# A change to a kernel

A Trainium2 kernel in Tile. Each change is traced through the code before it is run; then its result is given, and at the end why.

## The inputs

From the reference program:

~~~python
D_MODEL = 1024
BATCH = 1
SEQ = 256
DEPTH = 1
SB_HEADS = 8
SB_HEAD_DIM = 64
SB_WIDTH = SB_HEADS * SB_HEAD_DIM
SB_BLOCK = 128
GLA_HEADS = 4
GLA_DK = 64
GLA_DV = 128
GLA_KW = GLA_HEADS * GLA_DK
GLA_VW = GLA_HEADS * GLA_DV
GLA_RANK = 16
GLA_TAU = 16.0
GLA_CHUNK = 64
D_FF = 2816
CONV_WIDTH = 3
EPS = 1e-6
IN_SIZES = (SB_WIDTH, SB_WIDTH, SB_WIDTH,
            GLA_KW, GLA_KW, GLA_VW, GLA_VW,
            GLA_RANK,
            D_MODEL, D_MODEL)
IN_TOTAL = sum(IN_SIZES)
D_POOL = D_MODEL // 2
POOL_WINDOWS = (2, 4, 8, 16)
N_POOL_GROUPS = len(POOL_WINDOWS)
POOL_GROUP_DIM = D_POOL // N_POOL_GROUPS
V_HEAD_DIM = 64
N_HEADS = (D_MODEL // 2) // V_HEAD_DIM
D_ATTN = N_HEADS * V_HEAD_DIM
D_MIX = D_POOL + D_ATTN
QK_NOPE_DIM = 64
QK_ROPE_DIM = 32
QK_DIM = QK_NOPE_DIM + QK_ROPE_DIM
Q_LORA_RANK = D_MODEL // 4
KV_LORA_RANK = D_MODEL // 8
ROPE_THETA = 10000.0
Q_BLOCK = 128
D_IN_PROJ = D_POOL + Q_LORA_RANK + KV_LORA_RANK + QK_ROPE_DIM
N_EXPERTS = 32
def setup_inputs(seed=0):
    out = dict(first_inputs(seed))
    for name, value in second_inputs(seed + 1).items():
        if name != "x":
            out[name + "_2"] = value
    return out
def setup_inputs(seed=0):
    import zlib
    import numpy as np
    out = dict(_drawn_inputs(seed))
    spreads = {}
    factors = {'b_gate': 2.955, 'conv_b': 3.005, 'b_gate_up_2': 8.0, 'b_down_2': 8.0, 'b_router_2': 3.091}
    for name, (base, spread) in spreads.items():
        noise = np.random.default_rng([zlib.crc32(name.encode()), seed]).standard_normal(out[name].shape)
        drawn = base * np.exp(spread * noise) if base else spread * noise
        out[name] = __import__('jax').numpy.asarray(drawn.astype(out[name].dtype))
    for name, factor in factors.items():
        out[name] = (out[name] * factor).astype(out[name].dtype)
    return out
~~~

## The kernel

This version passes the check below. Parts that the changes do not touch are left out, as marked.

~~~python
from contextlib import ExitStack
import numpy as np
import concourse.bass as bass
import concourse.tile as tile
from concourse import mybir
F32 = mybir.dt.float32
F32R = mybir.dt.float32r
BF16 = mybir.dt.bfloat16
I32 = mybir.dt.int32
U32 = mybir.dt.uint32
AF = mybir.ActivationFunctionType
OP = mybir.AluOpType
AX = mybir.AxisListType
PSUM = bass.MemoryType.PSUM
PE = mybir.EngineType.PE
P = 128
T = 256
D = 1024
DC = 8
NF = 22
NE = 32
CAP = 64
EPS = 1e-6
NEG = -1.0e30
RING_A = 3
RING_B = 2
RING_C = 6
RING = RING_A + RING_B + RING_C
QSCALE = 96.0 ** -0.5
ALPHA = 1.702
LIMIT = 7.0
VEC = {}
# ... lines 33 to 38 left out
NVEC = _n
CST = {}
# ... lines 41 to 45 left out
NCST = _n
# ... lines 47 to 52 left out
TWO_PI = 6.283185307179586
MAGIC = 12582912.0
PI_LO = 3.1415925
TWO_PI_PARTS = (6.28125, 0.0019350051879882812, 3.0199159795074593e-07)
W_IN_ORDER = (("gqk", 1536), ("gv", 2048), ("sbq", 0), ("sbk", 512), ("sbv", 1024), ("gr", 2560),
# ... lines 58 to 61 left out
    def put(name, v):
        a, b = CST[name]
        c[:, a:b] = v
    put("suf", np.where(i[:, None] >= i[None, :], -1.0, 0.0))
    same = (i[:, None] // 64) == (i[None, :] // 64)
# ... lines 67 to 141 left out
def build(nc, tc, a, out, dump=lambda name, ap: None, upto=99):
    ctx = ExitStack()
    mm = nc.tensor.matmul
    act = nc.scalar.activation
    vtt = nc.vector.tensor_tensor
    vts = nc.vector.tensor_scalar
    stt = nc.vector.scalar_tensor_tensor
    with ctx:
        enter = ctx.enter_context
        enter(tc.manual_schedule(engines={PE, mybir.EngineType.SP}))
        cp = enter(tc.tile_pool(name="cp", bufs=1))
        ring = [enter(tc.tile_pool(name="ra", bufs=RING_A))] * RING_A
        aux = enter(tc.tile_pool(name="aux", bufs=4, space=PSUM))
        front = ExitStack()
        fenter = front.enter_context
        mmp = fenter(tc.tile_pool(name="mm", bufs=4, space=PSUM))
        hl = fenter(tc.tile_pool(name="hl", side="right", bufs=3))
        fc = fenter(tc.tile_pool(name="fc", side="right", bufs=1))
        rs = fenter(tc.tile_pool(name="rs", side="right", bufs=1))
        phase = ExitStack()
        ctx.push(phase)
        def table(name, after=None):
            phase.close()
            with tc.issue_after(after.ins) if after else ExitStack():
                pre = tc.keep_in_program_order(nc.scalar.preload_act_table_set(name))
            phase.enter_context(tc.issue_after(pre.ins if hasattr(pre, "ins") else pre))
        LNEXP = "natural_log_exp_and_others"
        table(LNEXP)
        def load(pool, name, shape, ap, rows=P):
            t = pool.tile(shape, F32, name=name)
            nc.sync.dma_start(out=t if rows == P else t[0:rows, :], in_=ap)
            return t
        def ring_tile():
            ring.append(ring.pop(0))
            return ring[-1].tile([P, 4096], F32, name="w")
        def wload(ap, n=4096):
            t = ring_tile()
            nc.sync.dma_start(out=t[:, :n], in_=ap)
            return t
        def eload(i):
            t = ring_tile()
            cuts = (0, 4096) if i < 6 * NE - 4 else (0, 2048, 4096) if i < 6 * NE - 1 else (0, 2048, 3072, 4096)
            for p, q in zip(cuts, cuts[1:]):
                nc.sync.dma_start(out=t[:, p:q], in_=a["wexp"][i // 6, i % 6, :, p:q])
            return t
        def bank(pool, name):
            return pool.tile([P, 512], F32, name=name)
        xs = ExitStack()
        xp = xs.enter_context(tc.tile_pool(name="xp", side="right", bufs=1))
        xT = xp.tile([P, DC, T], F32, name="xT")
# ... lines 192 to 200 left out
        def vec(name, j=0, n=1):
            s = VEC[name][0]
            return vecs[:, s + j:s + j + n]
        def const(name):
            s, e = CST[name]
            return cst[:, s:e]
        def const2(name):
            s, e = CS2[name]
            return cst2[:, s:e]
        ident = const2("ident")
        ones = cp.tile([P, P], F32, name="ones")
        nc.vector.memset(ones, 1.0)
        nones = fc.tile([P, P], F32, name="nones")
        nc.vector.memset(nones, -1.0)
        def rstd(ps, n, name, y=None):
            u = rs.tile([P, T], F32, name="rs_u")
            l = rs.tile([P, T], F32, name="rs_l")
            if y is None:
                y = rs.tile([P, T], F32, name=name)
# ... lines 220 to 227 left out
        def split(src, n, name="", pool=None):
            shape = [P, n]
            hi = (pool or hl).tile(shape, F32R, name=name + "hi")
            lo = (pool or hl).tile(shape, F32R, name=name + "lo")
            act(hi, src, AF.Copy)
            vtt(lo, src, hi[:].bitcast(F32), op=OP.subtract)
            return hi, lo
        def split3(src, k, n):
            hi = hl.tile([P, 1024], F32R, name="hi")
            lo = hl.tile([P, 1024], F32R, name="lo")
            hv = hi[:].rearrange("p (k n) -> p k n", k=k)
            lv = lo[:].rearrange("p (k n) -> p k n", k=k)
            act(hv, src, AF.Copy)
            vtt(lv, src, hv.bitcast(F32), op=OP.subtract)
            return hv, lv
        def unit_b(ps, hv, lv, xh, xl, nk, start=True, stop=True):
            for k in range(nk):
                mm(ps, hv[:, k, :], xh[:, k, :], start=start and k == 0, stop=False, skip_group_check=True)
                mm(ps, hv[:, k, :], xl[:, k, :], start=False, stop=False, skip_group_check=True)
            for k in range(nk):
                mm(ps, lv[:, k, :], xh[:, k, :], start=False, stop=stop and k == nk - 1, skip_group_check=True)
# ... lines 249 to 279 left out
        def run(gen):
            for _ in gen:
                pass
        def fill(gens, n):
            for _ in range(n):
                while gens:
                    try:
                        next(gens[0])
                        break
                    except StopIteration:
                        gens.pop(0)
        def colsum(sq, nk, ps, start=True, stop=True):
            for k in range(nk):
                mm(ps, ones, sq[:, k, :], start=start and k == 0, stop=stop and k == nk - 1, skip_group_check=True)
        sq = xp.tile([P, DC, T], F32, name="sq")
        xh = xp.tile([P, DC, T], F32R, name="xh")
        xl = xp.tile([P, DC, T], F32R, name="xl")
# ... lines 297 to 304 left out
        ap1 = ats.enter_context(tc.tile_pool(name="ap1", side="right", bufs=1))
        tp = ats.enter_context(tc.tile_pool(name="tp", side="right", bufs=2))
# ... lines 307 to 309 left out
        def s2():
            return ap1.tile([P, 512], F32, name="s2", bufs=3)
        wt = {}
        for j, (name, _) in enumerate(W_IN_ORDER):
            wt[name] = (lambda j=j: wload(a["win"][j].rearrange("p k n -> p (k n)")))
        gqk = ap1.tile([P, 4, T], F32, name="gqk")
        gq, gk = gqk[:, 0:2, :], gqk[:, 2:4, :]
        vv = ap1.tile([P, 4, 512], F32, name="vv")
        gv, sbv = vv[:, 0:2, :], vv[:, 2:4, :]
        qk = ap1.tile([P, 8, T], F32, name="qk")
        sbq, sbk = qk[:, 0:4, :], qk[:, 4:8, :]
        gr = ap1.tile([P, 4, T], F32, name="gr")
        gates = ap1.tile([P, 16, T], F32, name="gates")
        r0 = rs.tile([P, T], F32, name="r0")
        rcol = fc.tile([P, 2], F32, name="rcol")
        r0b = r0[:].unsqueeze(1).to_broadcast([P, 2, T])
        def ev_cols(dst, scale=None):
            def f(j, ps):
                o, i = dst[:, 2 * j:2 * j + 2, :], ps[:].rearrange("p (a t) -> p a t", a=2)
                if scale is None:
                    vtt(o, i, r0b, op=OP.mult)
                else:
                    stt(o, i, scale, r0b, op0=OP.mult, op1=OP.mult)
            return f
        def ev_gqk(j, ps):
            ev_cols((gq, gk)[j], (0.125, None)[j])(0, ps)
        def ev_rows(dst):
            def f(tt, ps):
                act(dst[:, tt, :], ps, AF.Copy, scale=rcol[:, tt:tt + 1])
            return f
        def later(f):
            yield from f()
# ... lines 342 to 349 left out
        wgs = tuple(ap1.tile([P, DC, 16], F32R, name=n) for n in ("wgh", "wgl"))
# ... lines 351 to 354 left out
        gaT = ap1.tile([16, T], F32, name="gaT")
        vtt(gaT, gaps[:16, :T], r0[0:16, :], op=OP.mult)
        rps = bank(aux, "aux")
        for tt in range(2):
# ... lines 359 to 373 left out
        for tt in range(2):
# ... lines 375 to 378 left out
        ls = ap1.tile([P, 2, 256], F32, name="ls")
        act(t1, aps, AF.Abs)
        act(t1, t1, AF.Exp, scale=-1.0)
# ... lines 382 to 390 left out
        cums = ap1.tile([P, 2, 4, 64], F32, name="ls")
# ... lines 392 to 394 left out
        qdki = ap1.tile([P, 4, T], F32, name="qdki")
        qd, ki = qdki[:, 0:2, :], qdki[:, 2:4, :]
        ke = ap1.tile([P, 2, T], F32, name="ke")
        fl = lambda t: (t if isinstance(t, bass.AP) else t[:]).rearrange("p k t -> p (k t)")
        dec = ap1.tile([P, 2, 4], F32, name="dec")
        act(e1, cumf, AF.Exp)
        vtt(fl(qd), fl(gq), e1, op=OP.mult)
        e2 = s2()
        act(e2, cumf, AF.Exp, scale=-1.0)
        vtt(fl(ki), fl(gk), e2, op=OP.mult)
# ... lines 405 to 409 left out
        vtt(fl(ke), fl(gk), e3, op=OP.mult)
        fill(fillers, 2)
        gm = ap1.tile([P, 1, 128], I32, name="gm")
        nc.vector.tensor_copy(gm[:, 0, :], const("glamask"))
        attT = ap1.tile([P, 2, 4, 128], F32, name="attT")
        nc.gpsimd.memset(attT, 0.0)
        kps = bank(aux, "aux")
        for tt in range(2):
# ... lines 418 to 428 left out
        ket = ap1.tile([P, 2, 2, 128], F32, name="ls")
# ... lines 430 to 445 left out
        S = ap1.tile([P, 3, 2, 128], F32, name="S")
# ... lines 447 to 452 left out
        og = [bank(aux, "aux") for _ in range(2)]
# ... lines 454 to 465 left out
        og_s = ap1.tile([P, 2, 2, T], F32, name="gqk")
        gsq = ap1.tile([P, 2, 512], F32, name="attT")
# ... lines 468 to 475 left out
        gl = ap1.tile([P, 2, 512], F32, name="qdki")
# ... lines 477 to 479 left out
        act(gl, gl, AF.Exp, scale=-0.5)
        vtt(gl[:].rearrange("p a b -> p (a b)"), gl[:].rearrange("p a b -> p (a b)"),
            og_s[:].rearrange("p a b t -> p (a b t)"), op=OP.mult)
        bmask = ap1.tile([P, 128], BF16, name="bmask")
        nc.vector.tensor_copy(bmask, const("sbmask"))
        bid = fc.tile([P, 128], BF16, name="bid")
        nc.vector.tensor_copy(bid, ident)
        sh = ap1.tile([P, 4, T], F32R, name="sh")
        sl = ap1.tile([P, 4, T], F32R, name="sl")
        fill(fillers, 5)
        def sb_z(h):
# ... lines 491 to 498 left out
            l = tp.tile([P, 512], F32, name="t1")[:, :384]
            sp = tp.tile([P, 512], F32, name="t2")[:, :384]
# ... lines 501 to 505 left out
        def sb_c(z, sp):
            suf = const("suf")
            mm(z[:, 0:256], suf, sp[:, 0:256], start=False, stop=False, skip_group_check=True)
            mm(z[:, 128:256], nones, sp[:, 256:384], start=False, stop=False, skip_group_check=True)
            mm(z[:, 256:384], suf, sp[:, 256:384], start=False, stop=True, skip_group_check=True)
            w = tp.tile([P, 512], F32, name="t3")[:, :384]
            act(w, z[:, :384], AF.Exp)
            return w
        def sb_o(h, w, ops):
            o = ops[(h % 2) * 64:(h % 2) * 64 + 64, 0:256]
            mm(o, sbv[:, 0, h * 64:(h + 1) * 64], w[:, 0:256], start=True, stop=False, skip_group_check=True)
            mm(o[:, 128:256], sbv[:, 1, h * 64:(h + 1) * 64], w[:, 256:384], start=False, stop=True,
               skip_group_check=True)
        def sb():
            for p in range(4):
                zz = [sb_z(2 * p + i) for i in range(2)]
                yield
                ww = [sb_c(*v) for v in zz]
                yield
                o = bank(mmp, "mm")
                for i in range(2):
                    sb_o(2 * p + i, ww[i], o)
                act(sh[:, p, :], o[:, :T], AF.Copy)
                vtt(sl[:, p, :], o[:, :T], sh[:, p, :].bitcast(F32), op=OP.subtract)
                yield
# ... lines 531 to 535 left out
        for i, _ in enumerate(sb()):
# ... lines 537 to 541 left out
        posi = ap1.tile([P, T], I32, name="posi")
        nc.gpsimd.dma_start(out=posi, in_=a["pos"].to_broadcast([P, T]))
        rope = const("rope")
        cs = fc.tile([P, T], F32, name="cs")
# ... lines 546 to 560 left out
        bg2 = fc.tile([P, 16], F32, name="bg2")
        vts(bg2, vec("b_gate", 0, 16), 0.5, None, op0=OP.mult)
        ghl = xp.tile([P, DC, T], F32R, name="sq")
# ... lines 564 to 576 left out
        yh = ap1.tile([P, DC, T], F32R, name="vv")
        yl = ap1.tile([P, DC, T], F32R, name="qk")
        wv = [w[:].rearrange("p (k n) -> p k n", k=4) for w in wb]
        for c2 in range(4):
# ... lines 581 to 588 left out
            ya = tp.tile([P, 512], F32, name="t1")
            yb = tp.tile([P, 512], F32, name="t2")
# ... lines 591 to 597 left out
        fh = xp.tile([P, DC, T], F32R, name="xh")
        flo = xp.tile([P, DC, T], F32R, name="xl")
        fg = xp.tile([P, DC, T], F32, name="sq")
# ... lines 601 to 603 left out
        def ev_out(t0):
            def f(j, ps):
# ... lines 606 to 610 left out
                q = tp.tile([P, 2, T], F32, name="t3")
# ... lines 612 to 621 left out
        def ffn_split(w, i):
            v = w[:].rearrange("p (k n) -> p k n", k=DC)
            return zip(*[split3(v[:, :, (2 * i + s) * 128:(2 * i + s + 1) * 128], DC, 128) for s in range(2)])
# ... lines 625 to 631 left out
        ring.extend([enter(tc.tile_pool(name="rb", side="left", bufs=RING_B))] * RING_B)
        tp = xs.enter_context(tc.tile_pool(name="fp", side="right", bufs=2))
        table("gelu_apprx_tanh_and_others")
        acc = [bank(aux, "aux") for _ in range(4)]
        apad = [tp.tile([P, T + 2], F32, name="apad%d" % i, bufs=1) for i in range(2)]
# ... lines 637 to 639 left out
        def ffn_pair(j, hv, lv):
# ... lines 641 to 645 left out
            g = tp.tile([P, T], F32, name="ffg")
            vtt(g, ps[:, T:2 * T], rf, op=OP.mult)
            b = tp.tile([P, T], F32, name="ffb")
# ... lines 649 to 653 left out
            hi = tp.tile([P, T], F32R, name="ffh", bufs=4)
            lo = tp.tile([P, T], F32R, name="ffl", bufs=4)
# ... lines 656 to 658 left out
        def ffn_out(k, hv, lv, cs=range(8), first=False, last=False):
            hi, lo = actq[k]
            for c in cs:
                o = acc[c // 2][:, (c % 2) * T:(c % 2 + 1) * T]
                w1 = hv[:, c * 128:(c + 1) * 128]
                w2 = lv[:, c * 128:(c + 1) * 128]
                mm(o, w1, hi, start=first and c % 2 == 0, stop=False, skip_group_check=True)
                mm(o, w1, lo, start=False, stop=False, skip_group_check=True)
                mm(o, w2, hi, start=False, stop=last, skip_group_check=True)
# ... lines 668 to 692 left out
        bX = enter(tc.tile_pool(name="bX", side="left", bufs=1))
        bx = ExitStack()
        b2x = bx.enter_context(tc.tile_pool(name="b2x", side="left", bufs=1))
        X = bX.tile([P, DC, T], F32, name="X")
        vh = b2x.tile([P, DC, T], F32R, name="vh")
        vl = b2x.tile([P, DC, T], F32R, name="vl")
        gfa = fc.tile([P, DC], F32, name="gfa")
# ... lines 700 to 708 left out
        for c2 in range(4):
            q = tp.tile([P, 2, 2, T], F32, name="nsq", bufs=2)
# ... lines 711 to 714 left out
            for i in range(2):
                q_ = tp.tile([P, T], F32, name=("ffh", "ffl")[i], bufs=4)
                vtt(q_, q[:, i, 0, :], q[:, i, 1, :], op=OP.add)
                sums.append(q_)
        y12 = b2x.tile([P, 2, T], F32, name="y12")
        r1, r12 = y12[:, 0, :], y12[:, 1, :]
        r12b = r12.unsqueeze(1).to_broadcast([P, 2, T])
        def norms():
# ... lines 723 to 726 left out
            u12 = tp.tile([P, 2, T], F32, name="u12", bufs=1)
            l12 = tp.tile([P, 2, T], F32, name="l12", bufs=1)
# ... lines 729 to 741 left out
        def ev_qkv(j, ps):
            if j == 0:
                vtt(qkv["qkl"][:, 0:2, :], ps[:].rearrange("p (a t) -> p a t", a=2), r12b, op=OP.mult)
            else:
                vtt(qkv["qkl"][:, 2, :], ps[:, 0:T], r12, op=OP.mult)
                vtt(qkv["kr"], ps[0:64, T:2 * T], r12[0:64, :], op=OP.mult)
# ... lines 748 to 751 left out
        b2 = front.enter_context(tc.tile_pool(name="b2", side="right", bufs=1))
# ... lines 753 to 759 left out
        wexp = [eload(i) for i in range(RING_A + RING_B - 2)]
        qkl = qkv["qkl"] = b2.tile([P, 3, T], F32, name="qkl")
        kr = qkv["kr"] = b2.tile([64, T], F32, name="kr")
        run(head)
        upad = b2.tile([P, 4, T + 16], F32, name="pa")
        nc.gpsimd.memset(upad[:, :, 0:16], 0.0)
        def ev_u(j, ps):
            vtt(upad[:, 2 * j:2 * j + 2, 16:], ps[:].rearrange("p (a t) -> p a t", a=2), r12b, op=OP.mult)
        ufill = [tile_b(w2s[1], DC, vh, vl, ev_u)]
        fill(ufill, 2)
        q2 = b2.tile([P, 3, T], F32, name="diff")
# ... lines 771 to 774 left out
        ra = b2.tile([P, 2, T], F32, name="pt", bufs=2)
        rb = b2.tile([P, 2, T], F32, name="pt", bufs=2)
# ... lines 777 to 779 left out
        act(rb, rb, AF.Exp, scale=-0.5)
# ... lines 781 to 790 left out
        ps = bank(mmp, "mm")
        mm(ps[64:128, 0:T], const("ksel")[0:64, :], kr, start=True, stop=True)
        krd = b2.tile([P, T], F32, name="krd")
        nc.vector.tensor_copy(krd[64:128, :], ps[64:128, 0:T])
        fill(ufill, 9)
        q4 = b2x.tile([P, 8, T], F32, name="vh")
        k4 = b2x.tile([P, 8, T], F32, name="vl")
        for i in range(2):
            nc.vector.tensor_copy(k4[64:128, 4 * i:4 * i + 4, :], krd[64:128, :].unsqueeze(1).to_broadcast([64, 4, T]))
        V = b2.tile([P, 2, 512], F32, name="V")
# ... lines 801 to 818 left out
        for tt in range(2):
# ... lines 820 to 822 left out
        sA = b2.tile([P, 4, T + 16], F32, name="pb")
        sB = b2.tile([P, 4, T + 16], F32, name="pc")
        W = T + 16
# ... lines 826 to 830 left out
        tmp = b2.tile([P, 4, 16], F32, name="ptmp")
        diff = b2.tile([P, 4, T], F32, name="diff")
        yp = b2.tile([P, 4, T], F32, name="pc")
# ... lines 834 to 839 left out
        q3 = b2.tile([P, 4, T], F32, name="pb")
        mh = b2.tile([P, DC, T], F32R, name="wq")
        ml = b2.tile([P, DC, T], F32R, name="ml")
# ... lines 843 to 864 left out
        bmla = b2.tile([P, 128], BF16, name="bmla")
        nc.vector.tensor_copy(bmla, const("mlamask"))
        def mla_s(h):
# ... lines 868 to 872 left out
            mx = b2.tile([P, 2], F32, name="mx", bufs=3)
# ... lines 874 to 876 left out
            pr = b2.tile([P, 384], F32, name="pr", bufs=3)
            sm = b2.tile([P, 2], F32, name="sm", bufs=3)
# ... lines 879 to 884 left out
        def mla_t(pr):
            ps = bank(mmp, "mm")
            for i in range(3):
                nc.tensor.transpose(ps[:, i * 128:(i + 1) * 128], pr[:, i * 128:(i + 1) * 128], ident)
            pt = b2.tile([P, 384], F32, name="pt", bufs=2)
            nc.scalar.copy(pt, ps[:, 0:384])
            return pt
        def mla_o(p, pts):
            ops = bank(mmp, "mm")
            for st_ in range(2):
                for i in range(2):
                    h = 2 * p + i
                    o = ops[i * 64:i * 64 + 64, 128 * st_:256]
                    mm(o, V[:, st_, h * 64:(h + 1) * 64], pts[i][:, 256 * st_:256 + 128 * st_], start=st_ == 0,
                       stop=st_ == 1, skip_group_check=True)
            act(q3[:, p, :], ops[:, 0:T], AF.Square)
            act(mh[:, 4 + p, :], ops[:, 0:T], AF.Copy, scale=vec("out_attn", p))
            stt(ml[:, 4 + p, :], ops[:, 0:T], vec("out_attn", p), mh[:, 4 + p, :].bitcast(F32),
                op0=OP.mult, op1=OP.subtract)
# ... lines 904 to 918 left out
        def out_part(half, ys, first):
            for k in range(4):
                kc = 4 * half + k
                hi, lo = split(wo2[half][:, k * 1024:(k + 1) * 1024], 1024)
                for tt in range(2):
                    s_ = slice(tt * 128, (tt + 1) * 128)
                    for nh in range(2):
                        n_ = slice(nh * 512, (nh + 1) * 512)
                        for part in range(3):
                            mm(ys[tt][nh], (mh, ml, mh)[part][:, kc, s_], (hi, hi, lo)[part][:, n_],
                               start=first and k == 0 and part == 0, stop=k == 3 and part == 2, skip_group_check=True)
                    yield
        def residual():
            for tt in range(2):
                for c in range(DC):
                    mm(yb[tt][c // 4][:, (c % 4) * 128:(c % 4 + 1) * 128], X[:, c, tt * 128:(tt + 1) * 128], ident,
                       start=c % 4 == 0, stop=False, skip_group_check=True)
                yield
        pm_ = pool_mix()
        hd = heads()
        res = residual()
        outp = [out_part(0, yb, False)]
        next(pm_)
        for step, _ in enumerate(hd):
# ... lines 943 to 947 left out
            if prs_done[0] and len(wexp) < RING_A + RING_B + 1:
                bx.close()
                ring[:0] = [enter(tc.tile_pool(name="rc", side="left", bufs=1))]
# ... lines 951 to 955 left out
        x2m = bX.tile([P, 2, D], F32, name="X")
        x2 = x2m
        for tt in range(2):
# ... lines 959 to 962 left out
        for _ in range(3):
            next(op1)
        sta = bank(mmp, "mm")
        for tt in range(2):
# ... lines 967 to 969 left out
        rt_ = b2.tile([P, 2], F32, name="rt_")
        vts(rt_, sta[:, 0:2], 1.0 / 512, EPS, op0=OP.mult, op1=OP.add)
        act(rt_, rt_, AF.Ln)
        act(rt_, rt_, AF.Exp, scale=-0.5)
        for tt in range(2):
# ... lines 975 to 979 left out
        ring[:0] = [enter(tc.tile_pool(name="rd", side="left", bufs=RING_C - 1))] * (RING_C - 1)
        mo = enter(tc.tile_pool(name="mo", side="right", bufs=1))
        rt = ExitStack()
        rp = rt.enter_context(tc.tile_pool(name="rp", side="right", bufs=1))
        pm = rt.enter_context(tc.tile_pool(name="pm", bufs=4, space=PSUM))
# ... lines 985 to 987 left out
        def token_rstd(name, src, junk):
            ss = mo.tile([P, 2, 2], F32, name="ss")
# ... lines 990 to 992 left out
            u = mo.tile([P, 2], F32, name="tr_u")
            l = mo.tile([P, 2], F32, name="tr_l")
            r = mo.tile([P, 2], F32, name=name)
# ... lines 996 to 1004 left out
        hT = rp.tile([P, 2, DC, 128], F32, name="hT")
        lps = bank(pm, "pm")
        for tt in range(2):
# ... lines 1008 to 1014 left out
        for tt in range(2):
# ... lines 1016 to 1018 left out
        for tt in range(2):
            for nh in range(2):
                mm(y[tt][nh], ident, x2m[:, tt, nh * 512:(nh + 1) * 512], start=True, stop=False, skip_group_check=True)
        rm = token_rstd("rm", lambda tt, nh: x2m[:, tt, nh * 512:(nh + 1) * 512],
                        rp.tile([P, 512], F32, name="junk"))
        lg = rp.tile([P, 2, NE], F32, name="lg")
        for tt in range(2):
            stt(lg[:, tt, :], lps[:, tt * NE:(tt + 1) * NE], rm[:, tt:tt + 1], br, op0=OP.mult, op1=OP.add)
        dump("lg", lg)
        mx = rp.tile([P, 2, 8], F32, name="rmx")
        ix = rp.tile([P, 2, 8], U32, name="rix")
        ixf = rp.tile([P, 2, 4], F32, name="rixf")
        g4 = rp.tile([P, 2, 4], F32, name="g4")
        gs = rp.tile([P, 2], F32, name="gs")
        for tt in range(2):
            nc.vector.max(mx[:, tt, :], lg[:, tt, :])
            nc.vector.max_index(ix[:, tt, :], mx[:, tt, :], lg[:, tt, :])
            vts(g4[:, tt, :], mx[:, tt, 0:4], mx[:, tt, 0:1], None, op0=OP.subtract)
            act(g4[:, tt, :], g4[:, tt, :], AF.Exp, accum_out=gs[:, tt:tt + 1])
        nc.vector.reciprocal(gs, gs)
        nc.vector.tensor_copy(ixf, ix[:, :, 0:4])
        vtt(g4, g4, gs[:].unsqueeze(2).to_broadcast([P, 2, 4]), op=OP.mult)
        oh = rp.tile([P, 8, NE], F32, name="roh")
        og = rp.tile([P, 8, NE], F32, name="rog")
        flat8 = lambda t: t[:].rearrange("p a b -> p (a b)").unsqueeze(2).to_broadcast([P, 8, NE])
        vtt(oh, const2("iota32").unsqueeze(1).to_broadcast([P, 8, NE]), flat8(ixf), op=OP.is_equal)
        vtt(og, oh, flat8(g4), op=OP.mult)
        M = rp.tile([P, 2, NE], F32, name="M")
        G = mo.tile([P, 2, NE], F32, name="G")
        nc.vector.tensor_reduce(M, oh[:].rearrange("p (t k) e -> p t e k", t=2), axis=AX.X, op=OP.add)
        nc.vector.tensor_reduce(G, og[:].rearrange("p (t k) e -> p t e k", t=2), axis=AX.X, op=OP.add)
        ps = bank(pm, "pm")
        uex = const2("uex")
# ... lines 1052 to 1056 left out
        pos = mo.tile([P, 2, NE], F32, name="pos1")
        stt(pos[:].rearrange("p a e -> p (a e)"), ps[:, 0:64], 1.0, M[:].rearrange("p a e -> p (a e)"),
            op0=OP.add, op1=OP.mult)
        cf = mo.tile([1, 3, NE], F32, name="cf")
        over = mo.tile([1, 7], F32, name="over")
        word = mo.tile([1, 7], I32, name="word")
        for b in range(3):
            stt(cf[:, b, :], ps[0:1, 64:96], float((b + 1) * CAP), const2("pow2")[0:1, :], op0=OP.is_gt, op1=OP.mult)
        nc.vector.tensor_reduce(over[:, 0:6], cf[:].rearrange("p b (h e) -> p (b h) e", h=2), axis=AX.X, op=OP.add)
        vtt(over[:, 6:7], over[:, 0:1], over[:, 1:2], op=OP.add)
        nc.vector.tensor_copy(word, over)
        rt.close()
        wk = enter(tc.tile_pool(name="wk", side="right", bufs=1))
        pgu = enter(tc.tile_pool(name="pgu", bufs=1, space=PSUM))
        pg = enter(tc.tile_pool(name="pg", bufs=2, space=PSUM))
        iota = const2("iota")
        def onehots(es, scale, name, block=0, t=None):
            if t is None:
                t = wk.tile([P, 2, len(es) * CAP], F32, name=name)
            for i, e in enumerate(es):
                for tt in range(2):
                    nc.gpsimd.tensor_scalar(t[:, tt, i * CAP:(i + 1) * CAP], iota[:, block * CAP:(block + 1) * CAP],
                                            pos[:, tt, e:e + 1], scale(e, tt), op0=OP.is_equal, op1=OP.mult)
            return t
        def rcol(e, tt):
            return rm[:, tt:tt + 1]
        def gcol(e, tt):
            return G[:, tt, e:e + 1]
        def gather(xg, oh, n, part):
            per = 512 // n
            ps = bank(pg, "tr")
            for j in range(per):
                for tt in range(2):
                    c = part * per + j
                    mm(ps[:, j * n:(j + 1) * n], x2m[:, tt, c * 128:(c + 1) * 128], oh[:, tt, :], start=tt == 0,
                       stop=tt == 1)
            cs_ = slice(part * per, (part + 1) * per)
            vtt(xg[:, cs_, :], ps[:].rearrange("p (a b) -> p a b", a=per),
                gf2[:, cs_].unsqueeze(2).to_broadcast([P, per, n]), op=OP.mult)
        def scatter(og, ot):
            ops = bank(pg, "tr")
            for tt in range(2):
                nc.tensor.transpose(ops[:, tt * 128:(tt + 1) * 128], og[:, tt, :], ident)
            nc.scalar.copy(ot, ops[:, 0:T])
        def hidden(e, xg, wg, wu, um):
            gu = [bank(pgu, "g"), bank(pgu, "u")]
            for i, ws in enumerate((wg, wu)):
                for hf in range(2):
                    q = 32 * (2 * i + hf)
                    mm(gu[i][hf * 64:hf * 64 + 64, :], ident[q:q + 32, q + e:q + e + 1].to_broadcast([32, CAP]),
                       bgu[q:q + 32, :], start=True, stop=False, skip_group_check=True)
                for k in range(DC):
                    for hf in range(2):
                        mm(gu[i][hf * 64:hf * 64 + 64, :], xg[:, k, :],
                           ws[k // 4][:, (k % 4) * D + hf * 512:(k % 4) * D + (hf + 1) * 512],
                           start=False, stop=k == DC - 1, skip_group_check=True)
                t = wk.tile([P, 512], F32, name="sg")
                if i == 0:
                    vts(um, gu[0], LIMIT, None, op0=OP.min)
                    act(t, um, AF.Sigmoid, scale=ALPHA)
                    vtt(um, um, t, op=OP.mult)
                else:
                    vts(t, gu[1], LIMIT, -LIMIT, op0=OP.min, op1=OP.max)
                    stt(um, t, 1.0, um, op0=OP.add, op1=OP.mult)
        def turn(um, at=None):
            ps = bank(pg, "tr")
            for j in range(4):
                nc.tensor.transpose(ps[:, j * 128:(j + 1) * 128], um[:, j * 128:(j + 1) * 128], ident)
            if at is None:
                at = wk.tile([P, 4, 2, CAP], F32, name="sg")
            nc.scalar.copy(at[:], ps[:].rearrange("p (a b c) -> p a b c", a=4, b=2))
            return at
        def down(at, wd):
            ps = bank(pg, "tr")
            for k in range(DC):
                for dh in range(2):
                    mm(ps[dh * 64:dh * 64 + 64, :], at[:, k % 4, k // 4, :],
                       wd[k // 4][:, (k % 4) * D + dh * 512:(k % 4) * D + (dh + 1) * 512],
                       start=k == 0, stop=k == DC - 1, skip_group_check=True)
            return ps
        def down_half(at, wdh):
            ps = bank(pg, "tr")
            for k in range(DC):
                r_ = slice((k % 2) * 64, (k % 2) * 64 + 64)
                mm(ps[r_, :], at[:, k % 4, k // 4, :], wdh[:, k * 512:(k + 1) * 512], start=k < 2, stop=k >= DC - 2,
                   skip_group_check=True)
            return ps
        def over_if(e, block):
            w = words[2 * (block - 1) + e // 16]
            return tc.If(((w >> (e % 16)) & 1) > 0, preferred_fallthrough_block=False)
        def over_hidden(e, w, block=1):
            onehots([e], rcol, "", block, oh_x)
            gather(xg_x, oh_x, CAP, 0)
            hidden(e, xg_x, w[0:2], w[2:4], stash[block - 1])
            if block < 3:
                with over_if(e, block + 1):
                    over_hidden(e, w, block + 1)
        def over_down(e, wd, block=1):
            onehots([e, e], gcol, "", block, og_x)
            scatter(og_x, ot_x)
            st_ = stash[block - 1]
            at_ = turn(st_)
            for dh, ps in enumerate(down_half(at_, w) for w in wd) if e == NE - 1 else ((None, down(at_, wd)),):
                nc.scalar.copy(st_, ps)
                for tt in range(2):
                    for d_ in range(2) if dh is None else (dh,):
                        r_ = slice(d_ * 64, d_ * 64 + 64) if dh is None else slice(0, 128)
                        mm(y[tt][d_], ot_x[r_, tt * 128:(tt + 1) * 128], st_[r_, :], start=False, stop=False,
                           skip_group_check=True)
            if block < 3:
                with over_if(e, block + 1):
                    over_down(e, wd, block + 1)
        def pair_onehots(e):
            return onehots([e, e + 1], rcol, "oh"), onehots([e, e + 1], gcol, "og")
        def combine(ot, ds, tt, rows=slice(0, 128), halves=(0, 1)):
            for dh in halves:
                mm(y[tt][dh], ot[rows, tt * 128:(tt + 1) * 128], ds[rows, dh * 512:(dh + 1) * 512], start=False,
                   stop=False, skip_group_check=True)
        def xg_tile():
            return wk.tile([P, DC, 2 * CAP], F32, name="xg")
        def ot_tile():
            return wk.tile([P, T], F32, name="ot", bufs=2)
        bdn = load(wk, "ds", [P, D], a["bdn"], rows=NE)
        gt = ot_tile()
        oh, og = pair_onehots(0)
        xg = xg_tile()
        for part in range(2):
            gather(xg, oh, 2 * CAP, part)
        ot = ot_tile()
        scatter(og, ot)
        ps = bank(pg, "tr")
        for tt in range(2):
            nc.tensor.transpose(ps[0:NE, tt * 128:(tt + 1) * 128], G[:, tt, :], ident)
        nc.scalar.copy(gt[0:NE, :], ps[0:NE, 0:T])
        pend = None
        for e in range(NE):
            while len(wexp) < 6 * e + 6:
                wexp.append(eload(len(wexp)))
            wg, wu, wd = (wexp[6 * e + 2 * i:6 * e + 2 * i + 2] for i in range(3))
            odd = e % 2
            um = wk.tile([P, 512], F32, name="um")
            if e == NE - 1:
                for nh in range(2):
                    ps = bank(pg, "tr")
                    mm(ps, ones[0:1, :], gfin[0:1, nh * 512:(nh + 1) * 512], start=True, stop=True)
                    nc.scalar.copy(gfin[:, nh * 512:(nh + 1) * 512], ps)
            hidden(e, xg[:, :, odd * CAP:(odd + 1) * CAP], wg, wu, um)
            if e == 0:
                for tt in range(2):
                    for nh in range(2):
                        mm(y[tt][nh], gt[0:NE, tt * 128:(tt + 1) * 128], bdn[0:NE, nh * 512:(nh + 1) * 512], start=False, stop=False,
                           skip_group_check=True)
            while len(wexp) < min(6 * e + 4 + RING, 6 * NE):
                wexp.append(eload(len(wexp)))
            if e == 0:
                at = turn(um)
            elif not odd:
                combine(*pend, 0)
                at = turn(um)
                combine(*pend, 1)
            elif e + 1 < NE:
                oh, og = pair_onehots(e + 1)
                xg = xg_tile()
                gather(xg, oh, 2 * CAP, 0)
                at = turn(um)
                gather(xg, oh, 2 * CAP, 1)
                ot_next = ot_tile()
                scatter(og, ot_next)
            else:
                combine(ot, ds, 0, slice(0, 64))
                at = turn(um, wk.tile([P, 4, 2, 2 * CAP], F32, name="xg")[:, :, :, 0:CAP])
                combine(ot, ds, 1, slice(0, 64))
                ot_last = ot_tile()
                scatter(onehots([e, e], gcol, "og"), ot_last)
            if not odd:
                ds = wk.tile([P, D], F32, name="ds")
            if e < NE - 1:
                ps = down(at, wd)
                for dh in range(2):
                    nc.scalar.copy(ds[odd * 64:odd * 64 + 64, dh * 512:(dh + 1) * 512], ps[dh * 64:dh * 64 + 64, :])
            if e == NE - 2:
                spare = ring_tile()
                stash = [spare[:, i * 512:(i + 1) * 512] for i in range(4)]
                gfin = spare[:, 2048:3072]
                xg_x = spare[:, 3072:3584].rearrange("p (k n) -> p k n", k=DC)
                oh_x = spare[:, 3584:3712].rearrange("p (a n) -> p a n", a=2)
                og_x = spare[:, 3712:3968].rearrange("p (a n) -> p a n", a=2)
                ot_x = stash[3][:, 0:T]
                nc.sync.dma_start(out=gfin[0:1, :], in_=a["gfin"])
                _, any_ = nc.values_load_multi_w_load_instructions(word[:, 6:7], min_val=0, max_val=131070)
                with tc.If(any_[0] > 0, preferred_fallthrough_block=False):
                    _, words = nc.values_load_multi_w_load_instructions(word[:, 0:6], min_val=0, max_val=65535)
                    nc.gpsimd.memset(spare[:, 0:2048], 0.0)
                    wx = [ring_tile() for _ in range(4)]
                    for x in range(NE):
                        with over_if(x, 1):
                            for i in range(4):
                                nc.sync.dma_start(out=wx[i], in_=a["wexp"][x, i])
                            over_hidden(x, wx)
                            for i in range(2):
                                nc.sync.dma_start(out=wx[i], in_=a["wexp"][x, 4 + i])
                            over_down(x, wx[0:2])
            while len(wexp) < min(6 * e + 6 + RING, 6 * NE):
                wexp.append(eload(len(wexp)))
            if odd and e + 1 < NE:
                pend = (ot, ds)
                ot = ot_next
        ds = wk.tile([P, D], F32, name="ds")
        ss = mo.tile([P, 2, 2], F32, name="ss")
        junk = wk.tile([P, 512], F32, name="sg")
        res = [stash[0:2], stash[2:4]]
        table(LNEXP, nc.scalar.copy(ds[:, 0:512], down_half(at, wd[0])))
        ps = down_half(at, wd[1])
        nc.scalar.copy(ds[:, 512:768], ps[:, 0:256])
        nc.vector.tensor_copy(ds[:, 768:1024], ps[:, 256:512])
        for tt in range(2):
            combine(ot_last, ds, tt, halves=(0,))
            act(junk, y[tt][0], AF.Square, accum_out=ss[:, tt, 0:1])
            vtt(res[tt][0], y[tt][0], gfin[:, 0:512], op=OP.mult)
        for tt in range(2):
            combine(ot_last, ds, tt, halves=(1,))
        u, b, r, l = (mo.tile([P, 2], F32, name=n) for n in ("fin_u", "fin_b", "fin_r", "fin_l"))
        vts(b, ss[:, :, 0], 1.0 / D, EPS, op0=OP.mult, op1=OP.add)
        for tt in range(2):
            c = slice(tt, tt + 1)
            act(junk, y[tt][1], AF.Square, accum_out=ss[:, tt, 1:2])
            act(l[:, c], ss[:, tt, 1:2], AF.Ln, scale=1.0 / D, bias=b[:, c])
            act(r[:, c], l[:, c], AF.Exp, scale=-0.5)
            stt(u[:, c], ss[:, tt, 1:2], 1.0 / D, b[:, c], op0=OP.mult, op1=OP.add)
            stt(u[:, c], r[:, c], u[:, c], r[:, c], op0=OP.mult, op1=OP.mult)
# ... lines 1287 to 1289 left out
        for tt in range(2):
            act(res[tt][0], res[tt][0], AF.Copy, scale=rf[tt])
            stt(res[tt][1], y[tt][1], rf[tt], gfin[:, 512:1024], op0=OP.mult, op1=OP.mult)
            for nh in range(2):
                nc.sync.dma_start(out=out[0, tt * 128:(tt + 1) * 128, nh * 512:(nh + 1) * 512], in_=res[tt][nh])
def kernel(**inputs):
    import concourse.bacc as _bacc
    from concourse.bass_utils import run_bass_kernel_spmd as _run
    nc = _bacc.Bacc("TRN2", target_bir_lowering=False, num_devices=1)
    arrays = layout(inputs)
    a = {k: nc.dram_tensor("in_" + k, v.shape, mybir.dt.from_np(v.dtype), kind="ExternalInput").ap()
         for k, v in arrays.items()}
    out = nc.dram_tensor("out_0", (1, T, D), F32, kind="ExternalOutput").ap()
    with tile.TileContext(nc) as tc:
        build(nc, tc, a, out)
    r = _run(nc, [{"in_" + k: v for k, v in arrays.items()}], core_ids=[0])
    return r.results[0]["out_0"]
~~~

## The check

Each version is built for the chip and then run in the instruction-level simulator with its race detector on. The run must end, and the outputs must be finite and agree with the reference within bounds. A version can fail by a data race, a semaphore race, a deadlock, NaN or inf, wrong values, a read of memory that it has not written, or a refusal by the build. The simulator fills memory that was never written with NaN and refuses most reads of bytes that still belong to an earlier tile. Tile gives a tile its slot at its first write; tiles of one tag take their slots in the order in which the code first writes them, while other ready work may be reordered; a deadlock over slots is found when the kernel is built.

## Change 1, to the kernel above

~~~diff
--- before.py
+++ after.py
@@ -26,6 +26,7 @@
 RING_B = 2
 RING_C = 6
 RING = RING_A + RING_B + RING_C
+EARLY = 2
 QSCALE = 96.0 ** -0.5
 ALPHA = 1.702
 LIMIT = 7.0
@@ -1057,22 +1058,23 @@
         pos = mo.tile([P, 2, NE], F32, name="pos1")
         stt(pos[:].rearrange("p a e -> p (a e)"), ps[:, 0:64], 1.0, M[:].rearrange("p a e -> p (a e)"),
             op0=OP.add, op1=OP.mult)
-        cf = mo.tile([1, 3, NE], F32, name="cf")
-        over = mo.tile([1, 7], F32, name="over")
-        word = mo.tile([1, 7], I32, name="word")
+        cf = rp.tile([1, 3, NE], F32, name="cf")
+        over = rp.tile([1, 8], F32, name="over")
+        word = mo.tile([1, 8], I32, name="word")
         for b in range(3):
             stt(cf[:, b, :], ps[0:1, 64:96], float((b + 1) * CAP), const2("pow2")[0:1, :], op0=OP.is_gt, op1=OP.mult)
         nc.vector.tensor_reduce(over[:, 0:6], cf[:].rearrange("p b (h e) -> p (b h) e", h=2), axis=AX.X, op=OP.add)
-        vtt(over[:, 6:7], over[:, 0:1], over[:, 1:2], op=OP.add)
+        nc.vector.tensor_reduce(over[:, 6:7], cf[:, 0, 0:EARLY], axis=AX.X, op=OP.add)
+        nc.vector.tensor_reduce(over[:, 7:8], over[:, 2:4], axis=AX.X, op=OP.add)
+        vtt(over[:, 6:7], over[:, 6:7], over[:, 7:8], op=OP.add)
         nc.vector.tensor_copy(word, over)
         rt.close()
         wk = enter(tc.tile_pool(name="wk", side="right", bufs=1))
         pgu = enter(tc.tile_pool(name="pgu", bufs=1, space=PSUM))
         pg = enter(tc.tile_pool(name="pg", bufs=2, space=PSUM))
         iota = const2("iota")
-        def onehots(es, scale, name, block=0, t=None):
-            if t is None:
-                t = wk.tile([P, 2, len(es) * CAP], F32, name=name)
+        def onehots(es, scale, name, block=0):
+            t = wk.tile([P, 2, len(es) * CAP], F32, name=name)
             for i, e in enumerate(es):
                 for tt in range(2):
                     nc.gpsimd.tensor_scalar(t[:, tt, i * CAP:(i + 1) * CAP], iota[:, block * CAP:(block + 1) * CAP],
@@ -1144,30 +1146,30 @@
         def over_if(e, block):
             w = words[2 * (block - 1) + e // 16]
             return tc.If(((w >> (e % 16)) & 1) > 0, preferred_fallthrough_block=False)
-        def over_hidden(e, w, block=1):
-            onehots([e], rcol, "", block, oh_x)
-            gather(xg_x, oh_x, CAP, 0)
-            hidden(e, xg_x, w[0:2], w[2:4], stash[block - 1])
-            if block < 3:
-                with over_if(e, block + 1):
-                    over_hidden(e, w, block + 1)
-        def over_down(e, wd, block=1):
-            onehots([e, e], gcol, "", block, og_x)
-            scatter(og_x, ot_x)
-            st_ = stash[block - 1]
-            at_ = turn(st_)
+        def over_hidden(e, wg, wu, um, xg_, block=1):
+            oh_ = onehots([e], rcol, "oh", block)
+            gather(xg_, oh_, CAP, 0)
+            hidden(e, xg_, wg, wu, um)
+        def over_down(e, wd, um, ot_, block=1):
+            scatter(onehots([e, e], gcol, "oh", block), ot_)
+            at_ = turn(um)
             for dh, ps in enumerate(down_half(at_, w) for w in wd) if e == NE - 1 else ((None, down(at_, wd)),):
-                nc.scalar.copy(st_, ps)
+                nc.scalar.copy(um, ps)
                 for tt in range(2):
                     for d_ in range(2) if dh is None else (dh,):
                         r_ = slice(d_ * 64, d_ * 64 + 64) if dh is None else slice(0, 128)
-                        mm(y[tt][d_], ot_x[r_, tt * 128:(tt + 1) * 128], st_[r_, :], start=False, stop=False,
+                        mm(y[tt][d_], ot_[r_, tt * 128:(tt + 1) * 128], um[r_, :], start=False, stop=False,
                            skip_group_check=True)
-            if block < 3:
-                with over_if(e, block + 1):
-                    over_down(e, wd, block + 1)
-        def pair_onehots(e):
-            return onehots([e, e + 1], rcol, "oh"), onehots([e, e + 1], gcol, "og")
+        def over_rest(e, wx, um, xgx, block):
+            with over_if(e, block):
+                for i in range(4):
+                    nc.sync.dma_start(out=wx[i], in_=a["wexp"][e, i])
+                over_hidden(e, wx[0:2], wx[2:4], um, xgx, block)
+                for i in range(2):
+                    nc.sync.dma_start(out=wx[i], in_=a["wexp"][e, 4 + i])
+                over_down(e, wx[0:2], um, wk.tile([P, T], F32, name="um"), block)
+                if block < 3:
+                    over_rest(e, wx, um, xgx, block + 1)
         def combine(ot, ds, tt, rows=slice(0, 128), halves=(0, 1)):
             for dh in halves:
                 mm(y[tt][dh], ot[rows, tt * 128:(tt + 1) * 128], ds[rows, dh * 512:(dh + 1) * 512], start=False,
@@ -1176,14 +1178,16 @@
             return wk.tile([P, DC, 2 * CAP], F32, name="xg")
         def ot_tile():
             return wk.tile([P, T], F32, name="ot", bufs=2)
+        stash = wk.tile([P, 512], F32, name="stash")
+        nc.gpsimd.memset(stash, 0.0)
         bdn = load(wk, "ds", [P, D], a["bdn"], rows=NE)
         gt = ot_tile()
-        oh, og = pair_onehots(0)
+        oh = onehots([0, 1], rcol, "oh")
         xg = xg_tile()
         for part in range(2):
             gather(xg, oh, 2 * CAP, part)
         ot = ot_tile()
-        scatter(og, ot)
+        scatter(onehots([0, 1], gcol, "oh"), ot)
         ps = bank(pg, "tr")
         for tt in range(2):
             nc.tensor.transpose(ps[0:NE, tt * 128:(tt + 1) * 128], G[:, tt, :], ident)
@@ -1206,56 +1210,62 @@
                     for nh in range(2):
                         mm(y[tt][nh], gt[0:NE, tt * 128:(tt + 1) * 128], bdn[0:NE, nh * 512:(nh + 1) * 512], start=False, stop=False,
                            skip_group_check=True)
-            while len(wexp) < min(6 * e + 4 + RING, 6 * NE):
-                wexp.append(eload(len(wexp)))
+                first_words = nc.values_load_multi_w_load_instructions(word[:, 0:2], min_val=0, max_val=65535)[1]
+            words = first_words
+            if odd and e >= EARLY:
+                with over_if(e, 1):
+                    over_hidden(e, wg, wu, stash, wk.tile([P, DC, CAP], F32, name="xg"))
+                    if e == NE - 1:
+                        over_down(e, wd, stash, ot_tile())
+            if odd:
+                while len(wexp) < min(6 * e + 4 + RING, 6 * NE):
+                    wexp.append(eload(len(wexp)))
             if e == 0:
                 at = turn(um)
             elif not odd:
                 combine(*pend, 0)
                 at = turn(um)
                 combine(*pend, 1)
+                if e >= EARLY:
+                    with over_if(e, 1):
+                        over_hidden(e, wg, wu, stash, wk.tile([P, DC, CAP], F32, name="ds"))
             elif e + 1 < NE:
-                oh, og = pair_onehots(e + 1)
+                oh = onehots([e + 1, e + 2], rcol, "oh")
                 xg = xg_tile()
                 gather(xg, oh, 2 * CAP, 0)
                 at = turn(um)
                 gather(xg, oh, 2 * CAP, 1)
                 ot_next = ot_tile()
-                scatter(og, ot_next)
+                scatter(onehots([e + 1, e + 2], gcol, "oh"), ot_next)
             else:
                 combine(ot, ds, 0, slice(0, 64))
                 at = turn(um, wk.tile([P, 4, 2, 2 * CAP], F32, name="xg")[:, :, :, 0:CAP])
                 combine(ot, ds, 1, slice(0, 64))
                 ot_last = ot_tile()
-                scatter(onehots([e, e], gcol, "og"), ot_last)
+                scatter(onehots([e, e], gcol, "oh"), ot_last)
+            while len(wexp) < min(6 * e + 4 + RING, 6 * NE):
+                wexp.append(eload(len(wexp)))
             if not odd:
                 ds = wk.tile([P, D], F32, name="ds")
             if e < NE - 1:
                 ps = down(at, wd)
                 for dh in range(2):
                     nc.scalar.copy(ds[odd * 64:odd * 64 + 64, dh * 512:(dh + 1) * 512], ps[dh * 64:dh * 64 + 64, :])
+            if EARLY <= e < NE - 1:
+                with over_if(e, 1):
+                    over_down(e, wd, stash, wk.tile([P, T], F32, name="um"))
             if e == NE - 2:
                 spare = ring_tile()
-                stash = [spare[:, i * 512:(i + 1) * 512] for i in range(4)]
+                res = [[spare[:, (2 * tt + nh) * 512:(2 * tt + nh + 1) * 512] for nh in range(2)] for tt in range(2)]
                 gfin = spare[:, 2048:3072]
-                xg_x = spare[:, 3072:3584].rearrange("p (k n) -> p k n", k=DC)
-                oh_x = spare[:, 3584:3712].rearrange("p (a n) -> p a n", a=2)
-                og_x = spare[:, 3712:3968].rearrange("p (a n) -> p a n", a=2)
-                ot_x = stash[3][:, 0:T]
+                xgx = spare[:, 3072:3584].rearrange("p (k n) -> p k n", k=DC)
                 nc.sync.dma_start(out=gfin[0:1, :], in_=a["gfin"])
-                _, any_ = nc.values_load_multi_w_load_instructions(word[:, 6:7], min_val=0, max_val=131070)
-                with tc.If(any_[0] > 0, preferred_fallthrough_block=False):
+                _, rest = nc.values_load_multi_w_load_instructions(word[:, 6:7], min_val=0, max_val=262143)
+                with tc.If(rest[0] > 0, preferred_fallthrough_block=False):
                     _, words = nc.values_load_multi_w_load_instructions(word[:, 0:6], min_val=0, max_val=65535)
-                    nc.gpsimd.memset(spare[:, 0:2048], 0.0)
                     wx = [ring_tile() for _ in range(4)]
                     for x in range(NE):
-                        with over_if(x, 1):
-                            for i in range(4):
-                                nc.sync.dma_start(out=wx[i], in_=a["wexp"][x, i])
-                            over_hidden(x, wx)
-                            for i in range(2):
-                                nc.sync.dma_start(out=wx[i], in_=a["wexp"][x, 4 + i])
-                            over_down(x, wx[0:2])
+                        over_rest(x, wx, stash, xgx, 1 if x < EARLY else 2)
             while len(wexp) < min(6 * e + 6 + RING, 6 * NE):
                 wexp.append(eload(len(wexp)))
             if odd and e + 1 < NE:
@@ -1264,7 +1274,6 @@
         ds = wk.tile([P, D], F32, name="ds")
         ss = mo.tile([P, 2, 2], F32, name="ss")
         junk = wk.tile([P, 512], F32, name="sg")
-        res = [stash[0:2], stash[2:4]]
         table(LNEXP, nc.scalar.copy(ds[:, 0:512], down_half(at, wd[0])))
         ps = down_half(at, wd[1])
         nc.scalar.copy(ds[:, 512:768], ps[:, 0:256])
~~~

### Trace

1. The diff, hunk by hunk.
 - Constants: `EARLY = 2`.
 - Router tail: `cf` and `over` move from `mo` to `rp`. `over` and `word` widen from 7 to 8 columns, and column 6 gets a new formula.
 - `onehots`: the `t` argument goes, so every call takes a `wk` tile.
 - `over_hidden`/`over_down`: buffers now come by argument, and recursion goes. New `over_rest` handles experts under 2 from block 1 and the others from block 2. `pair_onehots` goes.
 - Before the loop: `stash` is a `wk` tile of [P, 512]. The gate one-hots use tag "oh" and tag "og" disappears.
 - Loop: `first_words` is loaded at e = 0. New `If`s appear at odd e after `hidden`, at even e after `combine(*pend, 1)`, and after `down`. Weight loads move around them.
 - e = 30: `spare` now gives `res`, `gfin` and `xgx`; the `rest` block calls `over_rest`.
 - After the loop: the old `res` line goes.

2. The words. `over[:, 0:6]` is written by the first reduce. `over[:, 6:7]` sums `cf[:, 0, 0:EARLY]`, two elements. `over[:, 7:8]` sums columns 2 and 3, and the add joins them. All 8 columns are written before `nc.vector.tensor_copy(word, over)`. Columns 0 to 5 are each at most 65535, so column 6 is at most 3 + 131070 = 131073, under `max_val=262143`. Both copy operands are [1, 8]. `rt.close()` follows the last read of `cf` and `over`, so neither is used after `rp` is released.

3. Are the word indices right? `first_words` holds two values from `word[:, 0:2]`, and `words[2 * (block - 1) + e // 16]` with block 1 uses 0 or 1. For e = 2 it is word 0, for e = 31 word 1. In the `rest` block `words` holds six values, so block 3 with e = 31 uses index 5. The next trip resets `words = first_words`. All indices exist.

4. Tag "oh", one buffer. At odd e the order is `oh = onehots(... rcol, "oh")`, `gather` 0, `turn`, `gather` 1, then `scatter(onehots(... gcol, "oh"), ot_next)`. The last reader of the first tile is the matmul of `gather` 1, and PE order is fixed by `manual_schedule`. Those matmuls come before the transposes of `scatter`, so the second tile's first write can wait for them. The extra "oh" tiles in the `If`s are each consumed by their own `gather` or `scatter`. Pre-loop: both gathers precede the gate tile. That tag is closed by the reader order.

5. Tag "ot", two buffers, at e = 31. The pair tile of 30/31 is live until the two `combine(ot, ds, ...)` calls of this trip. The tile of 28/29 is last read at e = 30 by `combine(*pend, 1)`. `over_down(e, wd, stash, ot_tile())` takes that free slot, and after it `ot_last` takes it again. Two slots suffice.

6. Tag "xg", one buffer. At odd e = 3, `hidden(e, xg[:, :, odd * CAP:(odd + 1) * CAP], ...)` is the last read of the pair's tile. The `If` then writes its own [P, 8, 64] tile, and `xg_tile()` comes afterwards. At e = 31 the `at` in tag "xg" also comes afterwards. No tile is held across another's first write.

7. Tags "ds" and "um". At even e = 2 the `If` takes a "ds" tile after `combine(*pend, 1)`, the last read of the pair's `ds`; the new main `ds` is made later. "um" in `over_down` follows `turn(um)`, the last read of the main `um`. Both close by program order.

8. Ring. At odd e the first load loop reaches `6 * e + 4 + RING` tiles, so it needs the slots of `wg` and `wu`, which end with the `If` before it. At even e that load loop comes after the even `If`, again past the last reader. At e = 30, six tiles of expert 31, `spare` and four `wx` make 11, equal to `RING`.

9. Tag "sg". It has three kinds of tile. `hidden` makes `t = wk.tile([P, 512], F32, name="sg")` twice; `turn` makes `at = wk.tile([P, 4, 2, CAP], F32, name="sg")`; `junk` comes at the end. `wk` is opened with `bufs=1`, and none of these passes `bufs`, so there is one slot of 2048 bytes per partition. Does any new call make an "sg" tile while another is still to be read?

10. Odd trip, e = 3. `hidden` main (two `t`, each consumed at once), `If`: `over_hidden` (two more `t`), then `at = turn(um)`, then `down(at, wd)`, then `If`: `over_down`, whose `at_` is made after `down` has read `at`. In sequence every tile ends before the next begins. At e = 31 the `over_down` tile `at_` is made before the main `at`, which lives in "xg". Odd trips are clean.

11. Even trip, e = 2, the first with `e >= EARLY`. The order is `combine(*pend, 0)`, `at = turn(um)`, `combine(*pend, 1)`, then
 `with over_if(e, 1): over_hidden(e, wg, wu, stash, wk.tile([P, DC, CAP], F32, name="ds"))`.
 `at` is written to the "sg" slot by `nc.scalar.copy(at[:], ...)`. Its only reader is `ps = down(at, wd)`, below the `If`. Inside the `If`, `hidden` reaches `act(t, um, AF.Sigmoid, scale=ALPHA)`, the first write of a second "sg" tile.

12. Following the wait. The `t` of step 11 needs the slot that `at` holds. `at` is released once the matmuls of `down` have read it. Those matmuls stand after the `If` on PE, whose order is manual, and the `If` is a discrete unit that cannot be interleaved with outside instructions. So the `If` waits for `down`, and `down` stands behind the `If`. Could the tiles be written in the other order? Tiles of one tag are first written in code order: `at` first, then `t`. Could an untaken branch save it? The slot is assigned when the kernel is built, whatever `words` holds. The cycle recurs at e = 4, 6, and so on to 30.

13. Other places, briefly. `stash` is zeroed by `memset`, and `hidden` writes all of it before `turn` reads it. `gather` with n = 64 has `per` = 8 and fills all of `xgx` in one part. GpSimd gets only SBUF operands in `onehots`. `wk` gains 2048 bytes for `stash` and loses 1024 for "og"; the total cannot be formed from the printed lines.

14. Weighing. The values, ring and other tags hold together in the printed lines. The "sg" slot at e = 2 does not: it is requested inside an `If` while `at` is still to be read behind that `If`. This holds on every schedule and is met at build, ahead of any run-time effect. The forecast is a slot deadlock found by the build.

Verdict before the run: it deadlocks (chance of passing: 4 in 100).

### Result

The version deadlocked.

~~~text
DeadlockException: Deadlock detected!
Tile sg_5796 (needed by I-5733, BassTileConditionalBlock from kernel.py::1230) is waiting for a slot of tag 'sg' (without tag= or offset=, a tile's tag is its name) of pool 'wk' (bufs=1); all of that tag's slots are held by sg_5729.
If the tiles on a line above must be live at the same time, raise bufs= for their tag or give some of them another tag.
  line 1312, in kernel: with tile.TileContext(nc) as tc:
~~~

## Trying a fix

Steps 11 and 12 found this fault. The conditional block I-5733 from line 1230 is the even `If`; `sg_5796` is the `t` inside `hidden`, and `sg_5729` is the main `at`, held until `down`. A repair has to finish that block before `at` exists.

~~~diff
--- before.py
+++ after.py
@@ -1225,9 +1225,9 @@
             elif not odd:
                 combine(*pend, 0)
-                at = turn(um)
                 combine(*pend, 1)
                 if e >= EARLY:
                     with over_if(e, 1):
                         over_hidden(e, wg, wu, stash, wk.tile([P, DC, CAP], F32, name="ds"))
+                at = turn(um)
             elif e + 1 < NE:
                 oh = onehots([e + 1, e + 2], rcol, "oh")
~~~

Both `t` tiles of the block now end before `at` is first written, and only `down` follows `at`. The main `um` waits across the block, which makes no tile of its tag, and the "ds" slot is free after both `combine` calls. No space is added. The remaining risks are the space total of `wk`, registers for `first_words` held over the loop, and a later slot cycle; the printed order shows none of the last, so a pass is likelier. Chance of passing: 79 in 100.

The patched version passed the check.

The run confirms that the deadlock is gone and that the forecast's worries over `wk` space, registers and a later slot cycle did not come true; the patched version was not run on a chip. The patch cures the fault. It gives up the order in which the matmuls of `combine(*pend, 1)` stand between the transposes of `turn(um)` and `down(at, wd)`. "A repair has to finish that block before `at` exists" is too strong: a separate tag for `at` would also break this cycle, at the price of space.

## Why change 1 failed

The deciding rule comes from the language and the code: a tag with `bufs=1` holds one live tile, and an `If` is a discrete unit that cannot be interleaved with instructions outside it. A tile held across the block therefore denies its only slot to the helpers inside. Before the change no "sg" tile was made between `turn` and the last read of its result by `down`, and that protected these lines.

On a chip. The build stops while the instructions are being ordered, so no program exists and nothing reaches a chip.

The trace in hindsight. Steps 9, 11 and 12 decided it and hold: one slot of 4 × 2 × 64 × 4 = 2048 bytes, `at` held across the `If` at e = 2, and the wait of the `If` on `down`. Counted from the hunk header `+1210,62` of change 1, the message's line falls on `with over_if(e, 1):` of the even branch. The message does not print the trip; e = 2 follows from the order of the code.

The recurrence at e = 4 to 30 in step 12 was not observed, because the build stopped at the first. The patched version keeps the allocations of steps 2 to 8 and passed, so their slots, and the untotalled space of step 13, are accepted by the build. Whether the check's inputs take each `If` is not shown, so a pass does not prove the values behind each one. Step 2 leaned on the left-out values of `pow2`. The runs showed no second fault.

To carry over. When a conditional block is inserted between the write of a tile and its last read, list each tag that the helpers called inside it allocate, and check that the tiles held across the block leave free the slots of that tag which the helpers need.
